# A change to a kernel

A Trainium2 kernel in raw Bass for eight cores. Each change is traced through the code before it is run; then its result is given, and at the end why.

## The inputs

From the reference program:

~~~python
D_MODEL = 1024
BATCH = 16
SEQ = 2048
DEPTH = 2
N_MIXERS = 2
N_HEADS = 16
N_KV_HEADS = 4
HEAD_DIM = 64
GROUP = N_HEADS // N_KV_HEADS
Q_DIM = N_HEADS * HEAD_DIM
KV_DIM = N_KV_HEADS * HEAD_DIM
QKV_DIM = Q_DIM + 2 * KV_DIM
WINDOW = 128
BLOCK = 128
ROPE_THETA = 10000.0
CONV_WIDTH = 3
CONV_DIM = D_MODEL
D_FF = 2816
RMS_EPS = 1e-6
NEG_INF = -1e30
N_ATTN_LAYERS = (DEPTH + 1) // 2
N_CONV_LAYERS = DEPTH // 2
kernel_name = "hybrid_swa_shortconv_encoder"
def setup_inputs(seed: int = 0) -> dict:
    key = jax.random.key(seed)
    ks = jax.random.split(key, 12)
    f32 = jnp.float32
    def dense(k, shape, fan_in):
        return jax.random.normal(k, shape, f32) * fan_in ** -0.5
    return {
        "x": jax.random.normal(ks[0], (BATCH, SEQ, D_MODEL), f32),
        "positions": jnp.arange(SEQ, dtype=jnp.int32),
        "attn_w_qkv": dense(ks[1], (N_ATTN_LAYERS, D_MODEL, QKV_DIM), D_MODEL),
        "attn_sink": 0.5 * jax.random.normal(ks[2], (N_ATTN_LAYERS, N_HEADS), f32),
        "attn_w_o": dense(ks[3], (N_ATTN_LAYERS, Q_DIM, D_MODEL), Q_DIM),
        "conv_w_in": dense(ks[4], (N_CONV_LAYERS, D_MODEL, 3 * CONV_DIM), D_MODEL),
        "conv_w": dense(ks[5], (N_CONV_LAYERS, CONV_WIDTH, CONV_DIM), CONV_WIDTH),
        "conv_w_out": dense(ks[6], (N_CONV_LAYERS, CONV_DIM, D_MODEL), CONV_DIM),
        "norm_gains": 1.0 + 0.05 * jax.random.normal(ks[7], (DEPTH, 4, D_MODEL), f32),
        "ffn_w_gate_up": dense(ks[8], (DEPTH, D_MODEL, 2 * D_FF), D_MODEL),
        "ffn_conv_w": dense(ks[9], (DEPTH, CONV_WIDTH, D_FF), CONV_WIDTH),
        "ffn_w_down": dense(ks[10], (DEPTH, D_FF, D_MODEL), D_FF),
    }
~~~

## The kernel

This version passes the check below. Parts that the changes do not touch are left out, as marked.

~~~python
import contextlib
import math
import numpy as np
import concourse.bass as bass
import concourse.mybir as mybir
from concourse.bass_utils import run_bass_kernel_spmd
from concourse.alu_op_type import AluOpType as ALU
F32 = mybir.dt.float32
BF16 = mybir.dt.bfloat16
I32 = mybir.dt.int32
AF = mybir.ActivationFunctionType
D = 1024
S = 2048
NCH = 8
DFF = 2816
NFF = 22
EPS = 1e-6
PI = math.pi
PI_S = 3.1415925
NTOK = 4096
XW = 516
SKEW = 28.0
C_G = 0
C_CW = 64
C_FCW = 88
C_INVF = 220
C_PM = 222
C_MLO = 350
C_MHI = 478
C_TOT = 606
def push(h, v):
    i = len(h)
    h.append(v)
    while i > 0:
        j = (i - 1) >> 1
        if h[j] <= v:
            break
        h[i] = h[j]
        i = j
    h[i] = v
# ... lines 41 to 58 left out
class Op:
    __slots__ = ("eng", "fn", "dur", "vt", "preds", "dsem", "nbytes", "tab", "idx",
                 "succ", "left", "ready", "tok", "know", "pen", "slack")
    def __init__(self, eng, fn, dur, vt, dsem, nbytes, tab, pen):
        self.pen = pen
        self.eng = eng
        self.fn = fn
        self.dur = dur
        self.vt = vt
        self.dsem = dsem
        self.nbytes = nbytes
        self.tab = tab
        self.preds = set()
class Eng:
    def __init__(self, name, sem, is_pe=False):
        self.name = name
        self.sem = sem
        self.is_pe = is_pe
        self.cnt = 0
        self.known = {}
        self.seq = []
        self.now = {}
        self.later = []
        self.free = 0.0
class DSem:
    def __init__(self, sem):
        self.sem = sem
        self.cnt = 0
        self.prev = None
class Buf:
    __slots__ = ("w", "r", "excl")
    def __init__(self, excl=False):
        self.w = None
        self.r = []
        self.excl = excl
class Item:
    __slots__ = ("ap", "buf", "dsem", "edge", "sw")
    def __init__(self, ap, dsem=None, excl=False):
        self.ap = ap
        self.buf = Buf(excl)
        self.edge = Buf()
        self.dsem = dsem
class Ring:
    def __init__(self, items):
        self.items = items
        self.i = 0
        self.pending = []
        self.after = ()
    def next(self):
        it = self.items[self.i % len(self.items)]
        self.i += 1
        return it
class Banks:
    def __init__(self, items):
        self.idle = list(items)
    def get(self):
        return self.idle.pop(0)
    def put(self, it):
        self.idle.append(it)
class Graph:
    TABLE_LOAD = 1.3
    LAT = 0.1
    LAT_PE = 0.6
    LAT_DMA = 1.5
    def __init__(self, engs):
        self.ops = []
        self.engs = engs
        self.vt = 0.0
        self.slack = 0.0
    def op(self, eng, fn, dur, reads=(), writes=(), dsem=None, nbytes=0, tab=None, after=(), pen=3.0):
        o = Op(eng, fn, dur, self.vt, dsem, nbytes, tab, pen)
        o.idx = len(self.ops)
        o.slack = self.slack
        p = o.preds
        for b in reads:
            if b.w is not None:
                p.add(b.w)
            if b.excl:
                for t in b.r:
                    if t.eng is not eng:
                        p.add(t)
        for b in writes:
            p.update(b.r)
            if b.w is not None:
                p.add(b.w)
        p.update(after)
        if dsem is not None:
            if dsem.prev is not None:
                p.add(dsem.prev)
            dsem.prev = o
        for b in reads:
            b.r.append(o)
        for b in writes:
            b.w = o
            b.r = []
        p.discard(o)
        self.ops.append(o)
        return o
# ... lines 157 to 249 left out
def replay(eng, e):
    for it in eng.seq:
        if it[0] == "w":
            e.wait_ge(it[1], it[2])
        else:
            it[1](e).then_inc(it[2], it[3])
def t_mm(n):
    return max(0.03, n / 2400.0 + 0.0025)
def t_act(n, ptr=False):
    return 0.185 + n / 1200.0 + (0.093 if ptr else 0.0)
def t_dve(n, rate=1):
    return (151 + n / rate) / 960.0
def t_stt(n):
    return (208 + n) / 960.0
def f_mm(out, lhsT, rhs, start, stop):
    return lambda e: e.matmul(out, lhsT=lhsT, rhs=rhs, start=start, stop=stop)
def f_act(out, in_, func, scale=None, bias=None):
    kw = {}
    if scale is not None:
        kw["scale"] = scale
    if bias is not None:
        kw["bias"] = bias
    return lambda e: e.activation(out=out, in_=in_, func=func, **kw)
def f_tt(out, in0, in1, o):
    return lambda e: e.tensor_tensor(out=out, in0=in0, in1=in1, op=o)
def f_ts(out, in0, s1, s2, o0, o1=None):
    if o1 is None:
        return lambda e: e.tensor_scalar(out=out, in0=in0, scalar1=s1, scalar2=None, op0=o0)
    return lambda e: e.tensor_scalar(out=out, in0=in0, scalar1=s1, scalar2=s2, op0=o0, op1=o1)
def f_stt(out, in0, scalar, in1, o0, o1):
    return lambda e: e.scalar_tensor_tensor(out=out, in0=in0, scalar=scalar, in1=in1, op0=o0, op1=o1)
def f_copy(out, in_):
    return lambda e: e.tensor_copy(out=out, in_=in_)
def f_memset(ap, v):
    return lambda e: e.memset(ap, v)
def f_dma(out, in_):
    return lambda e: e.dma_start(out=out, in_=in_)
class Sub:
    def __init__(self, k, t0, t1, col, pool):
        self.k = k
        self.t0 = t0
        self.t1 = t1
        self.col = col
        self.pool = pool
    def win(self, lag):
        a = self.t0 - lag if self.t0 > 0 else 0
        b = self.t1 - lag if self.t1 < NTOK else NTOK
        return a, b
CELLS = (0, 258, XW)
CUT7 = 3842
def cells(a, b):
    return [i for i in range(2) if CELLS[i] < b and a < CELLS[i + 1]]
def build_program():
    nc = bass.Bass("TRN2", target_bir_lowering=False)
    def din(name, shape, dt=F32):
        return nc.dram_tensor(name, list(shape), dt, kind="ExternalInput").ap()
# ... lines 306 to 316 left out
    yT = nc.dram_tensor("yT", [2, D, S], F32, kind="ExternalOutput").ap()
    hd = nc.dram_tensor("hd", [D, NTOK], F32).ap()
    tabd = nc.dram_tensor("tabd", [3, 32, S], F32).ap()
    bqk = nc.dram_tensor("bqk", [10, 128, 1024], BF16).ap()
    bv = nc.dram_tensor("bv", [2, 128, 1024], BF16).ap()
    bo = nc.dram_tensor("bo", [8, 128, 1024], BF16).ap()
    bin_ = nc.dram_tensor("bin", [24, 128, 1024], BF16).ap()
    bout = nc.dram_tensor("bout", [8, 128, 1024], BF16).ap()
    bgu = nc.dram_tensor("bgu", [2, 44, 128, 1024], BF16).ap()
    bd = nc.dram_tensor("bd", [2, 8, 128, DFF], BF16).ap()
    with contextlib.ExitStack() as es:
        E = es.enter_context
        sem = lambda n: E(nc.semaphore(n))
        PE = Eng("pe", sem("s_pe"), is_pe=True)
        ACT = Eng("act", sem("s_act"))
        DVE = Eng("dve", sem("s_dve"))
        POOL = Eng("pool", sem("s_pool"))
        SP = Eng("sp", sem("s_sp"))
# ... lines 335 to 338 left out
        def dsem(n):
            d = DSem(sem(n))
            all_dsems.append(d)
            return d
        def sb(name, shape, dt):
            return E(nc.sbuf_tensor(name, shape, dt))
        def ring(name, n, shape, dt, dma=False):
            return Ring([Item(sb(f"{name}{i}", shape, dt), dsem(f"d_{name}{i}") if dma else None)
                         for i in range(n)])
        class Stream:
            def __init__(self, i):
# ... lines 350 to 352 left out
                self.act = sb(f"act{i}_", [128, NFF, XW], BF16)
                self.gs = ring(f"gs{i}_", 2, [128, XW], F32, True)
                self.yc = ring(f"gc{i}_", 2, [128, 512], F32, True)
                self.hl = Ring([self.gs.items[0], self.yc.items[0], self.gs.items[1], self.yc.items[1]])
                self.w = ring(f"w{i}_", 5, [128, 1024], BF16, True)
                self.sq = ring(f"sq{i}_", 2, [128, 512], BF16)
                self.rs = ring(f"rs{i}_", 1, [128, 512], F32)
# ... lines 360 to 363 left out
                self.st2 = [[dsem(f"d_su{i}_{c}_{p}") for p in range(2)] for c in range(NCH)]
                self.after = ()
                for k, it in enumerate(self.hl.items):
                    it.sw = dsem(f"d_hs{i}_{k}")
            def xcells(self, c, a, b):
                return [self.xB[c][k] for k in cells(a, b)]
            def acells(self, j, a, b):
                return [self.actB[j][k] for k in cells(a, b)]
        streams = [Stream(0), Stream(1)]
        hns = sb("hns", [128, NCH, 512], BF16)
        q_t = [sb(f"q{i}", [128, 2, 2048], BF16) for i in range(2)]
        k_t = [sb(f"k{i}", [128, 2, 512], BF16) for i in range(3)]
        v_t = [sb(f"v{i}", [128, 16, 128], BF16) for i in range(3)]
        cosT = Item(sb("cosT", [128, 512], F32))
        sinT = Item(sb("sinT", [128, 512], F32))
# ... lines 379 to 381 left out
        t2_r = ring("t2", 1, [128, 512], F32)
        pt_r = ring("pt", 6, [128, 512], BF16)
        rec_r = ring("rec", 2, [128, 512], F32)
        xs_r = ring("xs", 2, [128, 512], F32, True)
        wq_r = ring("wq", 3, [128, 1024], BF16, True)
        for i in range(2):
            xs_r.items[i].sw = dsem(f"d_xss{i}")
        for rg in (wq_r, streams[0].w):
            for i, it in enumerate(rg.items):
                it.sw = dsem(f"d_sw{len(rg.items)}_{i}")
        sqs_r = ring("sqs", 2, [128, 512], BF16)
# ... lines 393 to 395 left out
        pm = sb("pm", [128, 128], BF16)
        mlo4 = sb("mlo4", [128, 512], BF16)
        mhi4 = sb("mhi4", [128, 512], BF16)
        zo = sb("zo", [128, 4, 128], BF16)
        es4 = sb("es4", [128, 512], BF16)
        epst = sb("epst", [128, 1], F32)
        sinks = sb("sinks", [1, 16], F32)
# ... lines 403 to 407 left out
        bank = [Item(E(nc.psum_tensor(f"ps{i}", [128, 512], F32)), excl=True) for i in range(8)]
# ... lines 409 to 413 left out
        def hcells(c, a, b):
            return [hdB[c][k] for k in range(len(marks) - 1) if marks[k] < b and a < marks[k + 1]]
        hnsB = [Buf() for _ in range(NCH)]
        qB = [[[Buf() for _ in range(4)] for _ in range(4)] for _ in range(2)]
        kB = [[Buf() for _ in range(2)] for _ in range(3)]
        vB = [[Buf() for _ in range(4)] for _ in range(3)]
        cstB, constB, esB = Buf(), Buf(), Buf()
        tabB = [[Buf() for _ in range(4)] for _ in range(3)]
        cosB, sinB = [Buf() for _ in range(4)], [Buf() for _ in range(4)]
        def gcol(l, j, c):
            return cst[:, C_G + (l * 4 + j) * 8 + c: C_G + (l * 4 + j) * 8 + c + 1]
        castB = {}
        late = [False]
        def dma(dst, src, nb, reads, writes, hw, sw, after=()):
            if late[0]:
                return op(POOL, f_dma(dst, src), 0.55, reads, writes, dsem=sw, nbytes=nb, after=after)
            return op(SP, f_dma(dst, src), 0.4, reads, writes, dsem=hw, nbytes=nb, after=after)
        def load_w(rg, key, dst, src, n):
            for fn in rg.pending:
                fn()
            rg.pending = []
            it = rg.next()
            if key in castB:
                op(SP, f_dma(it.ap[:, 0:n], dst), 0.4, [castB[key]], [it.buf], dsem=it.dsem, nbytes=256 * n)
                return it
            castB[key] = Buf()
            op(POOL, f_dma(it.ap[:, 0:n], src), 0.55, [], [it.buf], dsem=it.sw, nbytes=512 * n, after=rg.after)
            sem_ = cast_sems[len(castB) % 8]
            def keep():
                op(SP, f_dma(dst, it.ap[:, 0:n]), 0.4, [it.buf], [castB[key]], dsem=sem_, nbytes=256 * n,
                   after=it.buf.r[-1:])
            rg.pending.append(keep)
            return it
        def mm(out, lhsT, rhs, first, last, reads, wbuf, n):
            return op(PE, f_mm(out, lhsT, rhs, first, last), t_mm(n), reads, [wbuf])
        def rstd(ss, n, rs):
            op(ACT, f_act(rs.ap[:, 0:n], ss.ap[:, 0:n], AF.Ln, scale=1.0 / D, bias=epst[:, 0:1]),
               t_act(n, True), [ss.buf, constB], [rs.buf], tab="exp")
            op(ACT, f_act(rs.ap[:, 0:n], rs.ap[:, 0:n], AF.Exp, scale=-0.5), t_act(n), [rs.buf], [rs.buf], tab="exp")
        op(SP, f_dma(cst[:, :], cstd[:, :]), 0.4, [], [cstB], dsem=misc[0], nbytes=310000)
        op(SP, f_dma(sinks[0:1, :], sinkd[:, :]), 0.4, [], [esB], dsem=misc[1], nbytes=64)
        op(DVE, f_memset(ones[:, :], 1.0), 0.2, [], [constB])
        op(DVE, f_memset(epst[:, :], EPS), 0.1, [], [constB])
        op(DVE, f_memset(zo[:, :, :], 0.0), 0.6, [], [constB])
        for n in range(4):
            op(DVE, f_memset(zo[32 * n:32 * n + 1, n, 64:128], 1.0), 0.1, [], [constB])
        op(DVE, f_memset(es4[:, :], 0.0), 0.5, [], [constB])
        op(DVE, f_memset(hs[:, :, :], 0.0), 0.2, [], hsB)
        op(DVE, f_copy(pm[:, :], cst[:, C_PM:C_PM + 128]), 0.25, [cstB], [constB])
        for i in range(4):
            op(DVE, f_copy(mlo4[:, i * 128:(i + 1) * 128], cst[:, C_MLO:C_MLO + 128]), 0.25, [cstB], [constB])
            op(DVE, f_copy(mhi4[:, i * 128:(i + 1) * 128], cst[:, C_MHI:C_MHI + 128]), 0.25, [cstB], [constB])
        for i in range(3):
            op(POOL, f_memset(v_t[i][:, :, 64:128], 1.0), 2.0, [], vB[i])
        op(ACT, f_act(es16[0:1, :], sinks[0:1, :], AF.Exp), 0.2, [esB], [esB], tab="exp")
        for n in range(4):
            for gg in range(4):
                h_ = 4 * n + gg
                op(DVE, f_ts(es4[32 * n:32 * n + 1, gg * 128:(gg + 1) * 128], ones[0:1, 0:128],
                             es16[0:1, h_:h_ + 1], None, ALU.mult), 0.25, [esB, constB], [constB])
        def rope_tables():
            gs_i, gc_i = streams[0].gs.items + streams[1].gs.items, streams[0].yc.items
            posi = gs_i[0]
            pos_i = posi.ap[:, 0:512].bitcast(I32)
            ang, uu, ki, a2 = gs_i[1], gs_i[2], gc_i[0], gc_i[1]
            ki_i = ki.ap[:, :].bitcast(I32)
            A, U, A2 = ang.ap[:, 0:512], uu.ap[:, 0:512], a2.ap[:, 0:512]
            outs = [t1_r.items[0], t1_r.items[1], t2_r.items[0]]
            op(SP, f_dma(pos_i, posd[:, :]), 0.4, [], [posi.buf], dsem=misc[2], nbytes=262144)
            op(DVE, f_ts(A, pos_i, cst[:, C_INVF:C_INVF + 1], None, ALU.mult), 0.7, [posi.buf, cstB], [ang.buf])
            for (off, dests) in ((0.0, ((0, 1.0), (1, -1.0))), (PI / 2, ((2, 1.0),))):
                d = t_dve(512, 2)
                op(DVE, f_ts(A2, A, off, None, ALU.add), d, [ang.buf], [a2.buf])
                op(DVE, f_ts(U, A2, 1.0 / (2 * PI), None, ALU.mult), d, [a2.buf], [uu.buf])
                op(DVE, f_copy(ki_i, U), d, [uu.buf], [ki.buf])
                op(DVE, f_copy(U, ki_i), d, [ki.buf], [uu.buf])
                op(DVE, f_stt(A2, U, -2 * PI, A2, ALU.mult, ALU.add), 0.7, [uu.buf, a2.buf], [a2.buf])
                op(DVE, f_ts(U, A2, PI, None, ALU.is_gt), d, [a2.buf], [uu.buf])
                op(DVE, f_stt(A2, U, -2 * PI, A2, ALU.mult, ALU.add), 0.7, [uu.buf, a2.buf], [a2.buf])
                op(DVE, f_ts(U, A2, -PI, None, ALU.is_lt), d, [a2.buf], [uu.buf])
                op(DVE, f_stt(A2, U, 2 * PI, A2, ALU.mult, ALU.add), 0.7, [uu.buf, a2.buf], [a2.buf])
                op(DVE, f_ts(A2, A2, -PI_S, PI_S, ALU.max, ALU.min), d, [a2.buf], [a2.buf])
                for (di, sc) in dests:
                    o = outs[di]
                    op(ACT, f_act(o.ap[:, :], A2, AF.Sin, scale=sc), t_act(512), [a2.buf], [o.buf], tab="sin")
                    for qd in range(4):
                        op(SP, f_dma(tabd[di, :, qd * 512:(qd + 1) * 512], o.ap[32 * qd:32 * qd + 32, :]), 0.4,
                           [o.buf], [tabB[di][qd]], dsem=tab_sems[16 + 4 * di + qd], nbytes=65536)
        def x_src(t, c):
            return xT[t // 4, c * 128:(c + 1) * 128, (t % 4) * 512:(t % 4) * 512 + 512]
        def a_norm(t, pool):
            st = streams[t] if t < 2 else None
            src = []
            def load(c):
                xi = xs_r.next()
                dma(xi.ap[:, :], x_src(t, c), 262144, [], [xi.buf], xi.dsem, xi.sw)
                return xi.ap[:, :], [xi.buf]
            for c in range(NCH):
                if st is not None:
                    xc = st.xcells(c, 0, XW)
                    op(SP, f_dma(st.x[:, c, 0:512], x_src(t, c)), 0.4, [], xc, dsem=st.st[c][0], nbytes=262144)
                    src.append((st.x[:, c, 0:512], xc))
            ss = pool.get()
            for c in range(NCH):
                xa, xb = src[c] if st is not None else load(c)
                sq = sqs_r.next()
                op(ACT, f_act(sq.ap[:, :], xa, AF.Square), t_act(512), xb, [sq.buf])
                mm(ss.ap[:, :], ones[:, :], sq.ap[:, :], c == 0, c == NCH - 1, [sq.buf, constB], ss.buf, 512)
            rs = rss_r.next()
            rstd(ss, 512, rs)
            pool.put(ss)
            for c in range(NCH):
                xa, xb = src[c] if st is not None else load(c)
                op(DVE, f_stt(hns[:, c, :], xa, gcol(0, 0, c), rs.ap[:, :], ALU.mult, ALU.mult),
                   t_stt(512), xb + [rs.buf, cstB], [hnsB[c]])
        def a_tables(t):
            p0 = (t % 4) * 512
            for r in range(4):
                dma(cosT.ap[32 * r:32 * r + 32, :], tabd[2, :, p0:p0 + 512], 65536, [tabB[2][t % 4]], [cosB[r]],
                    tab_sems[r], tab_sems[8 + r])
                dma(sinT.ap[32 * r:32 * r + 32, :], tabd[1 - r % 2, :, p0:p0 + 512], 65536, [tabB[1 - r % 2][t % 4]],
                    [sinB[r]], tab_sems[4 + r], tab_sems[12 + r])
        def load_q(kind, i):
            return load_w(wq_r, (kind, i), (bqk if kind == "qk" else bv)[i], (wqk if kind == "qk" else wv)[i], 1024)
        def a_rope(unit, dst, dst_bufs, pool):
            slot = load_q("qk", unit)
            bk = pool.get()
            for k in range(8):
                mm(bk.ap[:, :], slot.ap[:, k * 128:(k + 1) * 128], hns[:, k, :], k == 0, k == 7,
                   [slot.buf, hnsB[k]], bk.buf, 512)
            qb = qb_r.next()
            op(ACT, f_act(qb.ap[:, :], bk.ap[:, :], AF.Copy), t_act(512), [bk.buf], [qb.buf])
            t1 = t1_r.next()
            op(DVE, f_tt(t1.ap[:, :], bk.ap[:, :], cosT.ap[:, :], ALU.mult), t_dve(512), [bk.buf] + cosB, [t1.buf])
            pool.put(bk)
            sw = pool.get()
            mm(sw.ap[:, :], pm[:, :], qb.ap[:, :], True, True, [qb.buf, constB], sw.buf, 512)
            t2 = t2_r.next()
            op(DVE, f_tt(t2.ap[:, :], sw.ap[:, :], sinT.ap[:, :], ALU.mult), t_dve(512), [sw.buf] + sinB, [t2.buf])
            pool.put(sw)
            op(DVE, f_tt(dst, t1.ap[:, :], t2.ap[:, :], ALU.add), t_dve(512), [t1.buf, t2.buf], dst_bufs)
        def a_kv(t, pool):
            a_tables(t)
            for np_ in range(2):
                a_rope(8 + np_, k_t[t % 3][:, np_, :], [kB[t % 3][np_]], pool)
            w0 = load_q("v", 0)
            w1 = load_q("v", 1)
            for b in range(4):
                bk = pool.get()
                for k in range(8):
                    ws = w0 if k < 4 else w1
                    mm(bk.ap[:, 0:256], hns[:, k, b * 128:(b + 1) * 128], ws.ap[:, (k % 4) * 256:(k % 4) * 256 + 256],
                       k == 0, k == 7, [ws.buf, hnsB[k]], bk.buf, 256)
                op(ACT, f_act(v_t[t % 3][:, 4 * b:4 * b + 4, 0:64],
                              bk.ap[:, 0:256].rearrange("p (n d) -> p n d", d=64), AF.Copy),
                   t_act(256), [bk.buf], [vB[t % 3][b]])
                pool.put(bk)
        def a_q(t, pool):
            for np_ in range(2):
                for gg in range(4):
                    a_rope(np_ * 4 + gg, q_t[t % 2][:, np_, gg * 512:(gg + 1) * 512],
                           [qB[t % 2][2 * np_ + hf][b] for hf in range(2) for b in range(4)], pool)
        def a_att(t, spool, opool, after):
            nb = 16
            for b in range(4):
                i = (t % 4) * 4 + b
                for n in range(4):
                    np_, lo = n // 2, (n % 2) * 64
                    qs = q_t[t % 2][lo:lo + 64, np_, :].rearrange("p (g t) -> p g t", g=4)[:, :, b * 128:(b + 1) * 128]
                    qbuf = qB[t % 2][n][b]
                    pts = []
                    for kb in (i - 1, i, i + 1):
                        if not 0 <= kb < nb:
                            continue
                        tk = (t - t % 4) + kb // 4
                        bk = spool.get()
                        mm(bk.ap[:, :], k_t[tk % 3][lo:lo + 64, np_, (kb % 4) * 128:(kb % 4) * 128 + 128], qs,
                           True, True, [kB[tk % 3][np_], qbuf], bk.buf, 512)
                        pt = pt_r.next()
                        op(ACT, f_act(pt.ap[:, :], bk.ap[:, :], AF.Exp, scale=0.125), t_act(512),
                           [bk.buf], [pt.buf], tab="exp", after=after, pen=15.0)
                        spool.put(bk)
                        if kb != i:
                            mk = mlo4 if kb < i else mhi4
                            op(DVE, f_tt(pt.ap[:, :], pt.ap[:, :], mk[:, :], ALU.mult), t_dve(512, 2),
                               [pt.buf, constB], [pt.buf])
                        pts.append((tk, kb, pt))
                    od = opool.get()
                    for ii, (tk, kb, pt) in enumerate(pts):
                        mm(od.ap[:, :], v_t[tk % 3][:, (kb % 4) * 4 + n, :], pt.ap[:, :], ii == 0, False,
                           [vB[tk % 3][kb % 4], pt.buf], od.buf, 512)
                    mm(od.ap[:, :], zo[:, n, :], es4[:, :], False, True, [constB], od.buf, 512)
                    rc = rec_r.next()
                    op(ACT, f_act(rc.ap[64:128, :], od.ap[64:128, :], AF.Ln), t_act(512), [od.buf], [rc.buf], tab="exp")
                    op(ACT, f_act(rc.ap[64:128, :], rc.ap[64:128, :], AF.Exp, scale=-1.0), t_act(512),
                       [rc.buf], [rc.buf], tab="exp")
                    op(DVE, f_tt(qs, od.ap[0:64, :].rearrange("p (g t) -> p g t", g=4),
                                 rc.ap[64:128, :].rearrange("p (g t) -> p g t", g=4), ALU.mult), t_dve(512),
                       [od.buf, rc.buf], [qbuf])
                    opool.put(od)
        LAG = (0, 1, 2)
        def pre_norm(st, sub, lag, l, gj):
            w0, w1 = sub.win(lag)
            n, c0 = w1 - w0, sub.col
            ss = st.pool.get()
            for c in range(NCH):
                sq = st.sq.next()
                xc = st.xcells(c, c0, c0 + n)
                op(ACT, f_act(sq.ap[:, 0:n], st.x[:, c, c0:c0 + n], AF.Square), t_act(n), xc, [sq.buf])
                mm(ss.ap[:, 0:n], ones[:, :], sq.ap[:, 0:n], c == 0, c == NCH - 1, [sq.buf, constB], ss.buf, n)
            rs = st.rs.next()
            rstd(ss, n, rs)
            st.pool.put(ss)
            for c in range(NCH):
                xc = st.xcells(c, c0, c0 + n)
                op(DVE, f_stt(st.xbf[:, c, 2 * c0 + 1:2 * c0 + 1 + n], st.x[:, c, c0:c0 + n], gcol(l, gj, c),
                              rs.ap[:, 0:n], ALU.mult, ALU.mult), t_stt(n), xc + [rs.buf, cstB], xc)
        def fronts(st, subs, ph):
            lag = LAG[ph]
            for si, sub in enumerate(subs):
                w0, w1 = sub.win(lag)
                n, c0 = w1 - w0, sub.col
                cur = [b for c in range(NCH) for b in st.xcells(c, c0, c0 + n)]
                if w0 > 0:
                    if si == 0:
                        src, rb = hnsave[:, ph, :].rearrange("p (c o) -> p c o", o=1), [hnsaveB[ph]]
                    else:
                        pv = subs[si - 1]
                        pw0, pw1 = pv.win(lag)
                        pn = pw1 - pw0
                        src = st.xbf[:, :, 2 * pv.col + pn:2 * pv.col + pn + 1]
                        rb = [b for c in range(NCH) for b in st.xcells(c, pv.col, pv.col + pn)]
                    op(DVE, f_copy(st.xbf[:, :, 2 * c0:2 * c0 + 1], src), 0.2, rb + cur, [st.frontB[si]])
                if si == len(subs) - 1 and w1 < NTOK:
                    op(DVE, f_copy(hnsave[:, ph, :].rearrange("p (c o) -> p c o", o=1),
                                    st.xbf[:, :, 2 * c0 + n:2 * c0 + n + 1]), 0.3, cur, [hnsaveB[ph]])
        class Geo:
            def __init__(self, st, sub, si, lag):
                self.st = st
                self.w0, self.w1 = sub.win(lag)
                self.a0, self.a1 = sub.win(lag + 1)
                self.n = self.w1 - self.w0
                self.na = self.a1 - self.a0
                self.c0 = sub.col
                self.si = si
                self.sh = self.a0 - self.w0
        def proj(slot, ge, front):
            st = ge.st
            bk = st.pool.get()
            n = ge.na if front else ge.n
            m0 = 2 * ge.c0 + 1 + (ge.sh if front else 0)
            rb = [st.frontB[ge.si]] if front and ge.sh < 0 else []
            for k in range(NCH):
                mm(bk.ap[:, 0:n], slot.ap[:, k * 128:(k + 1) * 128], st.xbf[:, k, m0:m0 + n], k == 0, k == NCH - 1,
                   [slot.buf] + st.xcells(k, ge.c0, ge.c0 + ge.n) + rb, bk.buf, n)
            return bk
        def edge_in(ge, src, hrow):
            op(ACT, f_act(src.ap[:, 0:2], hs[:, hrow, :], AF.Copy), 0.2, [hsB[hrow]], [src.edge])
        def conv3(ge, src, hrow, wcol):
            s, n, na = src.ap, ge.n, ge.na
# ... lines 674 to 677 left out
            b0 = ge.sh + 1
            y = ge.st.yc.next()
            d = y.ap
            rd = [src.buf, src.edge, cstB]
            op(ACT, f_act(d[:, 0:na], s[:, b0 + 1:b0 + 1 + na], AF.Copy, scale=wcol(1)), t_act(na, True), rd, [y.buf])
            def tap(j, lo, hi):
                op(DVE, f_stt(d[:, lo:hi], s[:, b0 + j + lo:b0 + j + hi], wcol(j), d[:, lo:hi], ALU.mult, ALU.add),
                   t_stt(hi - lo), rd + [y.buf], [y.buf])
            e = S - ge.a0
            if 0 < e < na:
# ... lines 688 to 696 left out
        def down(st, subs, ph_lag, l, gj, nk, wsrc, movs, res, dst):
            info = []
            for sub in subs:
                a0, a1 = sub.win(ph_lag)
                info.append((sub, a0, a1 - a0, st.pool.get()))
            for m in range(NCH):
                bks = [st.pool.get() for _ in subs]
                for k0 in range(0, nk, 8):
                    kn = min(8, nk - k0)
                    sl = load_w(st.w, *wsrc(m, k0, kn), kn * 128)
                    for bk, (sub, a0, n, ss) in zip(bks, info):
                        for k in range(k0, k0 + kn):
                            for (lo, hi, mv, mb) in movs(sub, k, a0, n):
                                mm(bk.ap[:, lo:hi], sl.ap[:, (k - k0) * 128:(k - k0) * 128 + 128], mv, k == 0,
                                   k == nk - 1, [sl.buf] + mb, bk.buf, hi - lo)
                    yield kn * t_mm(512)
                for bk, (sub, a0, n, ss) in zip(bks, info):
                    c0 = sub.col
                    xc = st.xcells(m, c0, c0 + n)
                    sq = st.sq.next()
                    op(ACT, f_act(sq.ap[:, 0:n], bk.ap[:, 0:n], AF.Square), t_act(n), [bk.buf], [sq.buf])
                    op(ACT, f_act(st.x[:, m, c0:c0 + n], bk.ap[:, 0:n], AF.Copy, scale=gcol(l, gj, m)),
                       t_act(n, True), [bk.buf, cstB], xc)
                    st.pool.put(bk)
                    g.slack = 1.5 if m < NCH - 1 else 0.0
                    mm(ss.ap[:, 0:n], ones[:, :], sq.ap[:, 0:n], m == 0, m == NCH - 1, [sq.buf, constB], ss.buf, n)
                    g.slack = 0.0
            for si, (sub, a0, n, ss) in enumerate(info):
                c0 = sub.col
                rs = st.rs.next()
                rstd(ss, n, rs)
                st.pool.put(ss)
                for c in range(NCH):
                    hl = st.hl.next()
                    for (dst_ap, src_ap, nb, rb) in res(c, a0, n, hl.ap):
                        dma(dst_ap, src_ap, nb, rb, [hl.buf, hl.edge], hl.dsem, hl.sw, st.after)
                    xv = st.x[:, c, c0:c0 + n]
                    xc = st.xcells(c, c0, c0 + n)
                    op(DVE, f_tt(xv, xv, rs.ap[:, 0:n], ALU.mult), t_dve(n), xc + [rs.buf], xc)
                    op(DVE, f_tt(xv, xv, hl.ap[:, 0:n], ALU.add), t_dve(n), xc + [hl.buf, hl.edge], xc)
                    for (dst_ap, src_ap, nb, wb) in dst(c, a0, n, xv):
                        dma(dst_ap, src_ap, nb, xc, wb, st.st[c][si], st.st2[c][si])
        def split_seq(a0, n):
            if a0 < S < a0 + n:
                return [(a0, S - a0, 0), (S, a0 + n - S, S - a0)]
            return [(a0, n, 0)]
        def res_x(c, a0, n, hap):
            return [(hap[:, o:o + m], xT[a // S, c * 128:(c + 1) * 128, a % S:a % S + m], 512 * m, [])
                    for (a, m, o) in split_seq(a0, n)]
        def res_h(c, a0, n, hap):
            return [(hap[:, 0:n], hd[c * 128:(c + 1) * 128, a0:a0 + n], 512 * n, hcells(c, a0, a0 + n))]
        def dst_h(c, a0, n, xv):
            return [(hd[c * 128:(c + 1) * 128, a0:a0 + n], xv, 512 * n, hcells(c, a0, a0 + n))]
        def dst_y(c, a0, n, xv):
            return [(yT[a // S, c * 128:(c + 1) * 128, a % S:a % S + m], xv[:, o:o + m], 512 * m, [])
                    for (a, m, o) in split_seq(a0, n)]
        silus = {}
        def from_act(st):
            def movs(sub, k, a0, n):
                return [(0, n, st.act[:, k, sub.col:sub.col + n], st.acells(k, sub.col, sub.col + n))]
            return movs
        def ffn(st, t, subs, l):
# ... lines 759 to 763 left out
            yield 8 * t_mm(512)
            ges = [Geo(st, sub, si, lag) for si, sub in enumerate(subs)]
            for j in range(NFF):
                sg = load_w(st.w, ("gu", l, 2 * j), bgu[l, 2 * j], wgu[l, 2 * j], 1024)
                su = load_w(st.w, ("gu", l, 2 * j + 1), bgu[l, 2 * j + 1], wgu[l, 2 * j + 1], 1024)
                for ge in ges:
                    gb = proj(sg, ge, False)
                    gs = st.gs.next()
                    edge_in(ge, gs, l * NFF + j)
                    op(ACT, f_act(gs.ap[:, 2:2 + ge.n], gb.ap[:, 0:ge.n], AF.Copy), t_act(ge.n), [gb.buf], [gs.buf])
                    st.pool.put(gb)
                    ub = proj(su, ge, True)
                    y = conv3(ge, gs, l * NFF + j,
                              lambda jj, j=j: cst[:, C_FCW + (l * 3 + jj) * 22 + j:C_FCW + (l * 3 + jj) * 22 + j + 1])
                    av = st.act[:, j, ge.c0:ge.c0 + ge.na]
                    ab = st.acells(j, ge.c0, ge.c0 + ge.na)
                    silus[t, l] = op(ACT, f_act(av, y.ap[:, 0:ge.na], AF.Silu), t_act(ge.na), [y.buf], ab, tab="silu")
                    op(DVE, f_tt(av, av, ub.ap[:, 0:ge.na], ALU.mult), t_dve(ge.na), ab + [ub.buf], ab)
                    st.pool.put(ub)
                yield 16 * t_mm(512)
            hook(t, "gu", l)
            yield from down(st, subs, lag + 1, l, 3, NFF,
                            lambda m, k0, kn: (("d", l, m, k0), bd[l, m, :, k0 * 128:(k0 + kn) * 128],
                                               wd[l, m, :, k0 * 128:(k0 + kn) * 128]), from_act(st),
                            res_h, dst_h if l == 0 else dst_y)
        def conv_layer(st, t, subs):
# ... lines 790 to 793 left out
            yield 8 * t_mm(512)
            ges = [Geo(st, sub, si, lag) for si, sub in enumerate(subs)]
            xi = 0
            for m in range(8):
# ... lines 798 to 800 left out
                for ge in ges:
                    n = ge.n
                    xb = proj(sx, ge, False)
                    xrow = 8 + 2 * (xi % 3)
                    xi += 1
                    xsv = st.act[:, xrow:xrow + 2, :].rearrange("p a b -> p (a b)").bitcast(F32)[:, 0:n]
                    xsb = st.actB[xrow] + st.actB[xrow + 1]
                    op(ACT, f_act(xsv, xb.ap[:, 0:n], AF.Copy), t_act(n), [xb.buf], xsb)
                    st.pool.put(xb)
                    cb = proj(sc, ge, False)
                    cx = st.gs.next()
                    edge_in(ge, cx, 44 + m)
                    op(DVE, f_tt(cx.ap[:, 2:2 + n], cb.ap[:, 0:n], xsv, ALU.mult), t_dve(n), [cb.buf] + xsb, [cx.buf])
                    st.pool.put(cb)
                    bb = proj(sbt, ge, True)
                    y = conv3(ge, cx, 44 + m, lambda jj, m=m: cst[:, C_CW + jj * 8 + m:C_CW + jj * 8 + m + 1])
                    op(DVE, f_tt(st.act[:, m, ge.c0:ge.c0 + ge.na], y.ap[:, 0:ge.na], bb.ap[:, 0:ge.na], ALU.mult),
                       t_dve(ge.na), [y.buf, bb.buf], st.acells(m, ge.c0, ge.c0 + ge.na))
                    st.pool.put(bb)
                yield 24 * t_mm(512)
            yield from down(st, subs, lag + 1, 1, 1, 8, lambda m, k0, kn: (("out", m), bout[m], wout[m]), from_act(st),
                            res_h, dst_h)
        def wo_movs(sub, k, a0, n):
            t, o = a0 // 512, a0 % 512
            mv = q_t[t % 2][:, k // 4, (k % 4) * 512 + o:(k % 4) * 512 + o + n]
            bufs = [qB[t % 2][2 * (k // 4) + hf][b] for hf in range(2) for b in range(o // 128, (o + n + 127) // 128)]
            return [(0, n, mv, bufs)]
        def stream(st):
            for t in range(st.i, 8, 2):
                if t < 7:
                    subs = [Sub(t, 512 * t, 512 * t + 512, 0, st.pool)]
                else:
                    st.pool.idle.extend(side_pool.idle)
                    subs = [Sub(t, 3584, CUT7, 0, st.pool), Sub(t, CUT7, NTOK, 258, st.pool)]
                yield from down(st, subs, 0, 0, 1, 8, lambda m, k0, kn: (("o", m), bo[m], wo[m]), wo_movs, res_x, dst_h)
                hook(t, "wo", 0)
                yield from ffn(st, t, subs, 0)
                yield from conv_layer(st, t, subs)
                hook(t, "conv", 0)
                late[0] = True
                yield from ffn(st, t, subs, 1)
        def spread(fn, v0, span, slack=0.0):
            i0 = len(g.ops)
            keep = g.vt
            g.slack = slack
            fn()
            g.slack = 0.0
            n = len(g.ops) - i0
            for i in range(n):
                g.ops[i0 + i].vt = v0 + span * i / max(1, n)
            g.vt = keep
        side_pool = Banks(bank[6:8])
        s_pool, o_pool = Banks(bank[6:7]), Banks(bank[7:8])
        def side_qkv1(a):
            if a % 4 == 0:
                a_norm(a, side_pool)
                a_kv(a, side_pool)
            a_q(a, side_pool)
            a_norm(a + 1, side_pool)
            a_kv(a + 1, side_pool)
        def side_qkv2(a):
            a_q(a + 1, side_pool)
            if (a + 1) % 4 != 3:
                a_norm(a + 2, side_pool)
                a_kv(a + 2, side_pool)
        def hook(t, what, l):
            if t >= 6:
                return
            if what == "wo" and t % 2 == 0:
                spread(lambda: side_qkv1(t + 2), g.vt, 160.0, 2.5)
            elif what == "conv" and t % 2 == 0:
                spread(lambda: side_qkv2(t + 2), g.vt, 150.0, 2.5)
            elif what == "gu" and t % 2 == 1:
                last = silus[t, l]
                spread(lambda: a_att(t + 1 + l, s_pool, o_pool, [last]), g.vt, 130.0 if l == 0 else 76.0, 0.0)
        rope_tables()
        first = Banks(bank)
        spread(lambda: (a_norm(0, first), a_kv(0, first), a_q(0, first)), 0.0, 55.0)
        early = [o for o in g.ops if o.eng is DVE][-1:]
        streams[0].w.after = early
        for st in streams:
            st.after = early
        spread(lambda: (a_norm(1, first), a_kv(1, first)), 50.0, 25.0)
        spread(lambda: a_att(0, Banks(bank[0:3]), Banks(bank[3:5]), ()), 55.0, 55.0)
        rest = Banks(bank[5:8])
        spread(lambda: a_q(1, rest), 70.0, 25.0)
        spread(lambda: (a_norm(2, rest), a_kv(2, rest)), 80.0, 30.0)
        spread(lambda: a_att(1, Banks(bank[3:6]), Banks(bank[6:8]), ()), 110.0, 50.0)
        base = 110.0
        streams[0].pool, streams[1].pool = Banks(bank[0:3]), Banks(bank[3:6])
        gens = [stream(streams[0]), stream(streams[1])]
        at = [0.0, SKEW]
        alive = [True, True]
        end0 = 0.0
        while alive[0] or alive[1]:
            i = 1 if not alive[0] or (alive[1] and at[1] < at[0]) else 0
            w = at[i]
            if alive[0]:
                g.vt = base + (w if w < SKEW else 2 * w - SKEW)
            else:
                g.vt = base + 2 * end0 - SKEW + (w - end0)
            c = next(gens[i], None)
            if c is None:
                alive[i] = False
                if i == 0:
                    end0 = w
            else:
                at[i] = w + c
        order = g.schedule()
        g.emit(order)
        toks = [(e_.sem, e_.cnt) for e_ in engs if e_.cnt > 0] + [(d.sem, d.cnt) for d in all_dsems if d.cnt > 0]
        for e_ in engs:
            for (s_, v_) in toks:
                if e_.known.get(s_, 0) < v_:
                    e_.seq.append(("w", s_, v_))
        with nc.Block() as block:
            @block.tensor
            def _(e):
                replay(PE, e)
            @block.scalar
            def _(e):
                replay(ACT, e)
            @block.vector
            def _(e):
                replay(DVE, e)
            @block.gpsimd
            def _(e):
                replay(POOL, e)
            @block.sync
            def _(e):
                replay(SP, e)
    return nc
def _units(W, cols_list):
    K = W.shape[0]
    nk = K // 128
    Wr = W.reshape(nk, 128, W.shape[1])
    out = np.empty((len(cols_list), 128, nk * 128), np.float32)
    for i, ci in enumerate(cols_list):
        out[i] = Wr[:, :, ci].transpose(1, 0, 2).reshape(128, nk * 128)
    return out
def prep_shared(inp):
    f = lambda a: np.asarray(a, dtype=np.float32)
    wqkv = f(inp["attn_w_qkv"])[0]
    ar = np.arange(128)
    a64 = np.arange(64)
    pair = [np.concatenate([((2 * np_) * 4 + gg) * 64 + a64, ((2 * np_ + 1) * 4 + gg) * 64 + a64])
            for np_ in range(2) for gg in range(4)]
    sh = {}
    sh["wqk"] = _units(wqkv, pair + [1024 + np_ * 128 + ar for np_ in range(2)])
    Wr = wqkv.reshape(8, 128, 1536)
    sh["wv"] = np.stack([Wr[4 * u:4 * u + 4, :, 1280:1536].transpose(1, 0, 2).reshape(128, 1024) for u in range(2)])
    wo = f(inp["attn_w_o"])[0][np.concatenate(pair)]
    sh["wo"] = _units(wo, [m * 128 + ar for m in range(8)])
    sh["win"] = _units(f(inp["conv_w_in"])[0], [m * 128 + ar for m in range(24)])
# ... lines 955 to 957 left out
    for j in range(NFF):
        cols.append(j * 128 + ar)
        cols.append(DFF + j * 128 + ar)
    sh["wgu"] = np.stack([_units(gu[l], cols) for l in range(2)])
    wdn = f(inp["ffn_w_down"])
# ... lines 963 to 990 left out
_NC_CACHE = {}
def kernel(**inputs):
# ... lines 993 to 995 left out
    per = x.shape[0] // n_cores
# ... lines 997 to 1000 left out
    for c in range(n_cores):
        m = dict(sh)
        m["xT"] = np.ascontiguousarray(x[c * per:(c + 1) * per].transpose(0, 2, 1))
        in_maps.append(m)
    res = run_bass_kernel_spmd(nc, in_maps, core_ids=list(range(n_cores)))
    out = np.empty_like(x)
# ... lines 1007 to 1010 left out
~~~

## The check

Each version is built for the chip and then run in the instruction-level simulator with its race detector on. The run must end, and the outputs must be finite and agree with the reference within bounds. A version can fail by a data race, a semaphore race, a deadlock, NaN or inf, wrong values, a read of memory that it has not written, or a refusal by the build. The simulator fills memory that was never written with NaN and refuses most reads of bytes that still belong to an earlier tile.

## Change 1, to the kernel above

~~~diff
--- before.py
+++ after.py
@@ -577,40 +577,46 @@
             nb = 16
             for b in range(4):
                 i = (t % 4) * 4 + b
-                for n in range(4):
-                    np_, lo = n // 2, (n % 2) * 64
-                    qs = q_t[t % 2][lo:lo + 64, np_, :].rearrange("p (g t) -> p g t", g=4)[:, :, b * 128:(b + 1) * 128]
-                    qbuf = qB[t % 2][n][b]
+                for np_ in range(2):
                     pts = []
                     for kb in (i - 1, i, i + 1):
                         if not 0 <= kb < nb:
                             continue
                         tk = (t - t % 4) + kb // 4
-                        bk = spool.get()
-                        mm(bk.ap[:, :], k_t[tk % 3][lo:lo + 64, np_, (kb % 4) * 128:(kb % 4) * 128 + 128], qs,
-                           True, True, [kB[tk % 3][np_], qbuf], bk.buf, 512)
-                        pt = pt_r.next()
-                        op(ACT, f_act(pt.ap[:, :], bk.ap[:, :], AF.Exp, scale=0.125), t_act(512),
-                           [bk.buf], [pt.buf], tab="exp", after=after, pen=15.0)
-                        spool.put(bk)
-                        if kb != i:
-                            mk = mlo4 if kb < i else mhi4
-                            op(DVE, f_tt(pt.ap[:, :], pt.ap[:, :], mk[:, :], ALU.mult), t_dve(512, 2),
-                               [pt.buf, constB], [pt.buf])
-                        pts.append((tk, kb, pt))
-                    od = opool.get()
-                    for ii, (tk, kb, pt) in enumerate(pts):
-                        mm(od.ap[:, :], v_t[tk % 3][:, (kb % 4) * 4 + n, :], pt.ap[:, :], ii == 0, False,
-                           [vB[tk % 3][kb % 4], pt.buf], od.buf, 512)
-                    mm(od.ap[:, :], zo[:, n, :], es4[:, :], False, True, [constB], od.buf, 512)
-                    rc = rec_r.next()
-                    op(ACT, f_act(rc.ap[64:128, :], od.ap[64:128, :], AF.Ln), t_act(512), [od.buf], [rc.buf], tab="exp")
-                    op(ACT, f_act(rc.ap[64:128, :], rc.ap[64:128, :], AF.Exp, scale=-1.0), t_act(512),
-                       [rc.buf], [rc.buf], tab="exp")
-                    op(DVE, f_tt(qs, od.ap[0:64, :].rearrange("p (g t) -> p g t", g=4),
-                                 rc.ap[64:128, :].rearrange("p (g t) -> p g t", g=4), ALU.mult), t_dve(512),
-                       [od.buf, rc.buf], [qbuf])
-                    opool.put(od)
+                        pair = [pt_r.next() for _ in range(2)]
+                        bks = [spool.get() for _ in range(2)]
+                        for hf in range(2):
+                            lo = hf * 64
+                            qs = q_t[t % 2][lo:lo + 64, np_, :].rearrange("p (g t) -> p g t", g=4)
+                            mm(bks[hf].ap[:, :], k_t[tk % 3][lo:lo + 64, np_, (kb % 4) * 128:(kb % 4) * 128 + 128],
+                               qs[:, :, b * 128:(b + 1) * 128], True, True,
+                               [kB[tk % 3][np_], qB[t % 2][2 * np_ + hf][b]], bks[hf].buf, 256)
+                        for bk, pt in zip(bks, pair):
+                            op(ACT, f_act(pt.ap[:, :], bk.ap[:, :], AF.Exp, scale=0.125), t_act(512),
+                               [bk.buf], [pt.buf], tab="exp", after=after, pen=15.0)
+                            spool.put(bk)
+                            if kb != i:
+                                mk = mlo4 if kb < i else mhi4
+                                op(DVE, f_tt(pt.ap[:, :], pt.ap[:, :], mk[:, :], ALU.mult), t_dve(512, 2),
+                                   [pt.buf, constB], [pt.buf])
+                        pts.append((tk, kb, pair))
+                    for hf in range(2):
+                        n, lo = 2 * np_ + hf, hf * 64
+                        qs = q_t[t % 2][lo:lo + 64, np_, :].rearrange("p (g t) -> p g t", g=4)[:, :, b * 128:(b + 1) * 128]
+                        qbuf = qB[t % 2][n][b]
+                        od = opool.get()
+                        for ii, (tk, kb, pair) in enumerate(pts):
+                            mm(od.ap[:, :], v_t[tk % 3][:, (kb % 4) * 4 + n, :], pair[hf].ap[:, :], ii == 0, False,
+                               [vB[tk % 3][kb % 4], pair[hf].buf], od.buf, 512)
+                        mm(od.ap[:, :], zo[:, n, :], es4[:, :], False, True, [constB], od.buf, 512)
+                        rc = rec_r.next()
+                        op(ACT, f_act(rc.ap[64:128, :], od.ap[64:128, :], AF.Ln), t_act(512), [od.buf], [rc.buf], tab="exp")
+                        op(ACT, f_act(rc.ap[64:128, :], rc.ap[64:128, :], AF.Exp, scale=-1.0), t_act(512),
+                           [rc.buf], [rc.buf], tab="exp")
+                        op(DVE, f_tt(qs, od.ap[0:64, :].rearrange("p (g t) -> p g t", g=4),
+                                     rc.ap[64:128, :].rearrange("p (g t) -> p g t", g=4), ALU.mult), t_dve(512),
+                           [od.buf, rc.buf], [qbuf])
+                        opool.put(od)
         LAG = (0, 1, 2)
         def pre_norm(st, sub, lag, l, gj):
             w0, w1 = sub.win(lag)
@@ -872,7 +878,7 @@
                 spread(lambda: side_qkv2(t + 2), g.vt, 150.0, 2.5)
             elif what == "gu" and t % 2 == 1:
                 last = silus[t, l]
-                spread(lambda: a_att(t + 1 + l, s_pool, o_pool, [last]), g.vt, 130.0 if l == 0 else 76.0, 0.0)
+                spread(lambda: a_att(t + 1 + l, side_pool, side_pool, [last]), g.vt, 130.0 if l == 0 else 76.0, 0.0)
         rope_tables()
         first = Banks(bank)
         spread(lambda: (a_norm(0, first), a_kv(0, first), a_q(0, first)), 0.0, 55.0)
~~~

### Trace

1. The diff, hunk by hunk.
- Hunk 1, `a_att`: the loop over `n` becomes a loop over `np_`. Each key block takes two `pt` slots from `pt_r` and two PSUM banks from `spool`. It records two K=64 score matmuls (partitions 0:64 and 64:128, duration argument 256), then two Exp and, if `kb != i`, two masks. The value matmuls, the sink matmul, Ln, Exp and the final multiply follow per `hf` on one `od` from `opool`.
- Hunk 2, `hook`: the later `a_att` calls get `side_pool` as both pools instead of `s_pool` and `o_pool`. The banks are 6 and 7.

2. Does `spool.get()` always find two banks? `get` is `self.idle.pop(0)`, and an empty list would stop the build.
- `a_att(0, Banks(bank[0:3]), Banks(bank[3:5]))`: kb=0 takes banks 0,1 and returns them, giving [2,0,1]. kb=1 takes 2,0 and leaves [1,2,0].
- `a_att(1, Banks(bank[3:6]), Banks(bank[6:8]))` has three score banks and behaves the same way.
- `side_pool = Banks(bank[6:8])`: kb takes 6,7, and `spool.put(bk)` returns both in the zip loop. After the last kb the list is [6,7]. hf=0 takes 6 as `od` and returns it, giving [7,6]. hf=1 takes 7, giving [6,7].
- `side_qkv1` and `side_qkv2` run whole inside `spread`, and `a_norm`, `a_rope` and `a_kv` pair each get with a put. Both banks are idle whenever `hook` enters `a_att`.

3. Does tile 7 collide with the attention over banks 6 and 7? `st.pool.idle.extend(side_pool.idle)` runs when stream 1 starts t=7. `hook` returns for `t >= 6`, so the last attention is `a_att(7)` from `hook(5, "gu", 1)`, recorded earlier in that same generator. The last `side_qkv2(6)` comes from `hook(4, "conv")` on stream 0. Stream 0 stays within one yield of `at[1]` and started 28 ahead, so it is past tile 4 by then. Each bank is one `Item` with one `buf` under every pool, so a later writer takes `p.update(b.r)` and `p.add(b.w)`.

4. Do six `pt` slots suffice? `pt_r = ring("pt", 6, ...)`.
- t=0, b=0, i=0: kb=-1 is skipped, so kb=0,1. np_=0 takes slots 0,1 and 2,3. np_=1 takes 4,5 and 0,1. The value matmuls of np_=0 for both `hf` are recorded before np_=1 begins, so the Exp into slot 0 inherits them as readers.
- b=1, i=1: kb=0,1,2 take slots 2,3 / 4,5 / 0,1. That is six live slots of six, all distinct.
- t=3, b=3, i=15: kb=16 fails `0 <= kb < nb`, so four slots are live.
No group takes a seventh slot before its readers are recorded. The ring is exactly full in the middle trips.

5. Indices and values. Head `n = 2 * np_ + hf` and `lo = hf * 64` equal the old `np_, lo = n // 2, (n % 2) * 64`. The score operand is `q_t[..][lo:lo+64, np_, :]` viewed as [64, 4, 512] and cut to [64, 4, 128], which is 512 columns into one bank of 512 fp32. `pair[hf]` is filled from `bks[hf]` through the zip and read against `v_t[..][:, (kb % 4) * 4 + n, :]`; `zo[:, n, :]` is read against `es4`. The 256 reaches only `t_mm(n)`, a duration estimate, and no access pattern. `q_t` is written by `a_q` and `k_t`, `v_t` by `a_kv`, at unchanged places in the record.

6. Is `q_t` overwritten before its scores are taken? The final multiply writes `qs` under `qB[t % 2][n][b]`. All score matmuls of the pair read `qB[..][2*np_+hf][b]` and are recorded before it, so the write takes them through `p.update(b.r)`. hf=0 writes partitions 0:64 and hf=1 writes partitions 64:128, under separate buffers as before.

7. Two row tiles into one bank. The Trainium skill, page "PSUM — Partial Sum Buffer", states that writes from different row tiles into one bank at once collide, and that software has to keep them apart. The two paired matmuls go to `bks[0]` and `bks[1]`, which are different banks. Reuse of a bank across row tiles needs a separate check. With three banks, bank 0 is written from rows 0:64 at kb=0 and from rows 64:128 at kb=1. The Exp of kb=0 reads bank 0 in between and stands in `b.r`. The second matmul therefore follows an ACT instruction that follows the first matmul.

8. Score bank reused as `od` in `side_pool`. Bank 6 is written by the hf=0 score of the last kb, read by its Exp, then written by the first value matmul with `ii == 0` as start. That write takes the Exp from `b.r`. The start flag clears the written-bits of the whole bank on all four quadrants (M=128). The group of two or three value matmuls plus the sink matmul stays alone in that bank until `opool.put(od)`. The hf=1 group is in bank 7. The next score into bank 6 waits for the Ln and the DVE multiply, both readers of `od.buf`.

9. ACT and DVE on one bank. Scores are read by ACT alone. `od` is read by Ln, then by the multiply. `excl=True` adds readers on other engines as predecessors, and the multiply also reads `rc.buf`, written after Ln. `rec_r` has two slots, alternating with `hf`, and Ln lists `[rc.buf]` as written.

10. What separation goes with `s_pool` and `o_pool`? They kept scores in bank 6 and outputs in bank 7, and carried no wait of their own. The waits come from `bank[i].buf`, shared by all pools. `after=[last]` is still passed on every score Exp.

11. Deadlock. Every predecessor of an op is recorded earlier, so the graph has no cycle. `schedule` and `emit` are partly left out, and how they turn predecessors into waits is not printed. The change adds no DMA, no semaphore, no SBUF tensor and no instruction. It changes the recorded order, the banks and `pt` slots taken, and one duration. Neighbouring matmuls on TensorE now alternate row halves. The Trainium skill, page "TensorE: Matmul & The Clock Gate", states that matmuls start and end in program order, so an increment on a later one covers the earlier.

12. Weighing. No pool runs empty, the ring holds six of six, and head indices match the old mapping. Every reused bank and slot is ordered through its own buffer. The riskiest new access is the first value matmul into bank 6 or 7 straight after the score Exp on that bank. It is closed by `p.update(b.r)` in `Graph.op`, which makes the write follow that Exp. The version is expected to pass.

Verdict before the run: it passes the check (chance of passing: 90 in 100).

### Result

The version passed the check. It also gave the right result on a Trainium2 chip.

## Why change 1 passed

A near version failed with a data race:

~~~text
PsumBankConflict: PSUM bank conflict (core 0): PE WRITE(ps2) and the earlier PE WRITE(ps2) both use PSUM bank 2, partitions 0-31, and nothing orders them: the earlier instruction is PE instruction #172 and engine PE is only synchronized with PE instructions through #163. PSUM collision: two Tensor Engine matmuls from different row tiles (stationary operands at SBUF partitions 0 and 64, tiling mode 64x128) write the same PSUM bank quadrant (partitions 0-127 and 0-127) without ordering. The PE array runs different row tiles of one tiling mode concurrently; on trn2 this is NRT error 1004 (PSUM_COLLISION) at 4 or more fp32 columns per matmul and silently wrong sums at 1-2 columns.
[cut]
~~~

From that version to this one (the hunks that bear on the fault; one other is left out):

~~~diff
--- before.py
+++ after.py
@@ -585,14 +585,12 @@
                         tk = (t - t % 4) + kb // 4
                         pair = [pt_r.next() for _ in range(2)]
-                        for gp in range(2):
-                            bk = spool.get()
-                            for hf in range(2):
-                                lo = hf * 64
-                                qs = q_t[t % 2][lo:lo + 64, np_, :].rearrange("p (g t) -> p g t", g=4)
-                                mm(bk.ap[:, hf * 256:hf * 256 + 256],
-                                   k_t[tk % 3][lo:lo + 64, np_, (kb % 4) * 128:(kb % 4) * 128 + 128],
-                                   qs[:, 2 * gp:2 * gp + 2, b * 128:(b + 1) * 128], True, True,
-                                   [kB[tk % 3][np_], qB[t % 2][2 * np_ + hf][b]], bk.buf, 128)
-                            pt = pair[gp]
+                        bks = [spool.get() for _ in range(2)]
+                        for hf in range(2):
+                            lo = hf * 64
+                            qs = q_t[t % 2][lo:lo + 64, np_, :].rearrange("p (g t) -> p g t", g=4)
+                            mm(bks[hf].ap[:, :], k_t[tk % 3][lo:lo + 64, np_, (kb % 4) * 128:(kb % 4) * 128 + 128],
+                               qs[:, :, b * 128:(b + 1) * 128], True, True,
+                               [kB[tk % 3][np_], qB[t % 2][2 * np_ + hf][b]], bks[hf].buf, 256)
+                        for bk, pt in zip(bks, pair):
                             op(ACT, f_act(pt.ap[:, :], bk.ap[:, :], AF.Exp, scale=0.125), t_act(512),
                                [bk.buf], [pt.buf], tab="exp", after=after, pen=15.0)
@@ -883,5 +879,5 @@
             elif what == "gu" and t % 2 == 1:
                 last = silus[t, l]
-                spread(lambda: a_att(t + 1 + l, s_pool, o_pool, [last]), g.vt, 130.0 if l == 0 else 76.0, 0.0)
+                spread(lambda: a_att(t + 1 + l, side_pool, side_pool, [last]), g.vt, 130.0 if l == 0 else 76.0, 0.0)
         rope_tables()
         first = Banks(bank)
~~~

The change puts the two heads of a pair next to each other on TensorE: one score matmul with its stationary operand at partitions 0:64, the next at 64:128. These are different row tiles. The Trainium skill, page "PSUM — Partial Sum Buffer", states that different row tiles must not write one bank at the same time and that software has to keep them apart; the message says the same.

The line that keeps it right is `bks = [spool.get() for _ in range(2)]`, with `bks[hf].ap[:, :]` as output: each row tile has a bank of its own. Passing `side_pool` as the score pool supplies the two banks, where `s_pool` holds one. When a bank of the three-bank score pools later passes to the other row tile, the Exp that read it stands in `b.r`, and `p.update(b.r)` puts that write behind ScalarE.

The near version took one `bk` per `gp` and wrote `bk.ap[:, hf * 256:hf * 256 + 256]` from both halves. Disjoint columns do not help in one bank, and no other engine's read stood between the two writes. The message names stationary operands at partitions 0 and 64, tiling mode 64x128, on bank 2, so the pair is likely these two matmuls. Its TensorE synchronization reached #163, short of #172.

The trace in hindsight. Step 7 decided it: separate banks `bks[0]` and `bks[1]`, with an Exp between reuses. Recounted: kb=0 takes banks 0,1, kb=1 takes 2,0, so bank 0 passes to rows 64:128. One detail is false: steps 2 and 8 take the order of `side_pool` to be [6,7] at every entry. `side_qkv1(2)` makes 25 gets (16 in `a_q`, 1 in `a_norm`, 8 in `a_kv`), so `a_att(2)` enters with [7,6] and the two banks swap roles. Two banks are still idle there, so the conclusions stand.

The last step ranked the value matmul after the Exp as riskiest; the near version's run points to step 7's paired writes instead.

Step 11 left `schedule` and `emit` open; the pass settles that the emitted waits suffice for this schedule. The message shows that `p.add(b.w)` between two TensorE writes alone did not count as ordering. Step 3's "stays within one yield" concerns the order of recording, which the loop over `at` fixes at build time, and that step needs it. The shared `buf` orders later writers of a bank, but it would not keep one group from overwriting another that is still open in that bank.

To carry over. When a change makes matmuls of one tiling mode with stationary operands at different start partitions (here 0 and 64) neighbours on TensorE, check that they do not write the same PSUM bank quadrant without a wait or an explicit drain between them (here each has its own bank), since disjoint columns of one bank quadrant still collide. Check also that the pool holds enough banks, and that a reader on another engine for which TensorE waits, or an explicit wait or drain on TensorE, stands between reuses of a bank by the other row tile.
